# A change to a kernel

A Trainium2 kernel in raw Bass. Each change is traced through the code before it is run; then its result is given, and at the end why.

## The inputs

From the reference program:

~~~python
D_MODEL = 1024
BATCH = 1
SEQ = 512
DEPTH = 2
N_MIXERS = 4
F32 = jnp.float32
ROPE_THETA = 10000.0
DEEPNORM_ALPHA = (2.0 * DEPTH) ** 0.25
DEEPNORM_BETA = (8.0 * DEPTH) ** -0.25
LN_EPS = 1e-5
NEG_INF = -1e30
D_FF = ((8 * D_MODEL + 3 * 256 - 1) // (3 * 256)) * 256
RWKV_HEAD_DIM = 64
RWKV_HEADS = D_MODEL // RWKV_HEAD_DIM
RWKV_LORA_DECAY = 64
RWKV_LORA_ICLR = 64
RWKV_LORA_GATE = 128
RWKV_GN_EPS = 64e-5
GDN_HEAD_DIM = 128
GDN_HEADS = D_MODEL // GDN_HEAD_DIM
GDN_CONV = 4
GDN_CHUNK = 64
GDN_QKV = 3 * GDN_HEADS * GDN_HEAD_DIM
GDN_PROJ = 4 * GDN_HEADS * GDN_HEAD_DIM + 2 * GDN_HEADS
DIFF_HEADS = 8
DIFF_HEAD_DIM = D_MODEL // (2 * DIFF_HEADS)
ATTN_Q_BLOCK = 128
SWA_HEAD_DIM = 64
SWA_Q_HEADS = D_MODEL // SWA_HEAD_DIM
SWA_KV_HEADS = SWA_Q_HEADS // 8
SWA_WINDOW = 128
SWA_QKV = (SWA_Q_HEADS + 2 * SWA_KV_HEADS) * SWA_HEAD_DIM
N_MIXERS_2 = 2
SSD_D_INNER = 2 * D_MODEL
SSD_HEAD_DIM = 64
SSD_N_HEADS = SSD_D_INNER // SSD_HEAD_DIM
SSD_N_GROUPS = 4
def setup_inputs(seed=0):
    out = dict(first_inputs(seed))
    for name, value in second_inputs(seed + 1).items():
        if name != "x":
            out[name + "_2"] = value
    return out
def setup_inputs(seed=0):
    import zlib
    import numpy as np
    out = dict(_drawn_inputs(seed))
    spreads = {}
    factors = {'rwkv_w1': 5.496,
     'rwkv_w2': 5.271,
     'rwkv_a0': 3.896,
     'rwkv_gn_g': 6.497,
     'rwkv_gn_b': 7.539,
     'gdn_norm_g': 6.526,
     'ssd_conv_b_2': 3.652,
     'ssd_d_2': 8.0,
     'ssd_norm_w_2': 4.989,
     'moe_b_router_group_2': 8.0,
     'moe_b_router_expert_2': 8.0}
    for name, (base, spread) in spreads.items():
        noise = np.random.default_rng([zlib.crc32(name.encode()), seed]).standard_normal(out[name].shape)
        drawn = base * np.exp(spread * noise) if base else spread * noise
        out[name] = jnp.asarray(drawn.astype(out[name].dtype))
    for name, factor in factors.items():
        out[name] = (out[name] * factor).astype(out[name].dtype)
    return out
~~~

## The kernel

This version passes the check below. Parts that the changes do not touch are left out, as marked.

~~~python
import concourse.bass as bass
import numpy as np
from concourse import mybir
from concourse.alu_op_type import AluOpType as ALU
from contextlib import ExitStack
F32 = mybir.dt.float32
I32 = mybir.dt.int32
U32 = mybir.dt.uint32
ACT = mybir.ActivationFunctionType
AX = mybir.AxisListType
P = 128
T = 512
# ... lines 13 to 15 left out
BANK = 512
LAYERS = 2
# ... lines 18 to 32 left out
    def sb(self, name, shape, dt=F32):
        return self.stack.enter_context(self.nc.sbuf_tensor(f"{self.name}_{name}", shape, dt))
    def ps(self, name, shape, dt=F32):
        return self.stack.enter_context(self.nc.psum_tensor(f"{self.name}_{name}", shape, dt))
    def sem(self, name):
        s = self.stack.enter_context(self.nc.semaphore(f"{self.name}_{name}"))
        self.sems.append(s)
        return s
# ... lines 41 to 57 left out
        self.tile, self.sem, self.pieces, self.total = tile, sem, pieces, 0
# ... lines 59 to 67 left out
    def __init__(self, k, st, ring, shape, space=None):
# ... lines 69 to 72 left out
        self.first = k.ahead.view([P] + shape)
# ... lines 74 to 96 left out
    def __init__(self, eng, sem, start=0):
        self.eng, self.sem, self.n = eng, sem, start
# ... lines 99 to 102 left out
def accumulate(nc, out, pairs):
    for i, (lhsT, rhs) in enumerate(pairs):
        last = nc.tensor.matmul(out, lhsT, rhs, start=(i == 0), stop=(i == len(pairs) - 1))
    return last
def keep_busy(nc, k, out, n):
    for _ in range(n):
        nc.tensor.matmul(out, k.ident[:, :], k.causal[:, 1, :], start=True, stop=True)
# ... lines 110 to 115 left out
    def __init__(self, nc, k, st, ada_w, ada_b, ga_dram, chunks, sums, per=4):
        self.nc, self.k, self.ga_dram, self.chunks, self.sums = nc, k, ga_dram, chunks, sums
        self.half = self.CW // 2
        self.w = [ada_w[l].rearrange("(k p) n -> p k n", p=P) for l in range(LAYERS)]
        self.b = ada_b
        self.per, self.parts = per, DK // per
        self.ring = st.sb("ada_ring", [P, 2, per, self.CW])
        self.acc, self.bias, self.row = st.sb("ada_acc", [P, self.CW]), st.sb("ada_bias", [P, self.CW]), st.sb("ada_row", [1, self.CW])
# ... lines 124 to 128 left out
        self.rows = 0
# ... lines 130 to 202 left out
    ps = st.ps("ada_sums", [P, BANK])
# ... lines 204 to 206 left out
    parts = (slice(0, HALF), slice(HALF, DK))
    scale, shift = turn
    with Stage(nc, "const") as st:
        rows = [st.sb(f"rows{i}", [P, P]) for i in range(len(tables))]
        sig = st.sb("sig", [P, DK])
        w, acc = st.sb("ada_w", [P, N, DK, CW]), st.sb("ada_acc", [P, N, CW])
        turned, xt, sums = st.ps("turned", [P, len(tables), BANK]), st.ps("xt", [P, 2, BANK]), st.ps("sums", [P, 2, BANK])
        loaded = [st.sem(f"loaded{i}") for i in range(len(tables))]
        w_in = [[st.sem(f"w_in{n}_{half}") for half in range(2)] for n in range(N)]
        ready, turned_done = st.sem("pool_step"), st.sem("turned_done")
# ... lines 217 to 376 left out
        self.nc, self.k, self.ga, self.g, self.b, self.turn, self.out, self.at = nc, k, ga, g, b, turn, out, at
# ... lines 378 to 380 left out
        self.var_done, self.root_done, self.inv_done, self.scaled_done = (st.sem("var_done"), st.sem("root_done"), st.sem("inv_done"),
                                                                          st.sem("scaled_done"))
        self.first_done, self.second_done, self.turned = st.sem("first_half_done"), st.sem("second_half_done"), st.sem("turned")
        self.taken_a, self.taken_d, self.cols_done = st.sem("taken_by_act"), st.sem("taken_by_dve"), st.sem("cols_done")
        self.stored, self.pool_step = st.sem("stored"), st.sem("pool_step")
# ... lines 386 to 390 left out
        scale, shift = self.turn
# ... lines 392 to 399 left out
    def vector_tile(self, step, tt, ys, ready=None, ps=None):
# ... lines 401 to 444 left out
        step = Chain(pool, self.pool_step)
# ... lines 446 to 480 left out
def project_norm_stage(nc, k, name, h, n_k, w, ga_row, ln_g, ln_b, turn, out, at, ahead=True, follow=False):
    RING, PER = 4, 2
# ... lines 483 to 561 left out
    def __init__(self, nc, k, st, name, width, fold=None):
        self.nc, self.k, self.width = nc, k, width
        self.fold = fold if fold is not None else (lambda ap: ap)
        self.ps = st.ps("seven", [P, self.BANKS, BANK])
# ... lines 566 to 568 left out
        self.c11_done, self.c12_done, self.c21_done, self.c22_done = (st.sem(f"{n}_done") for n in ("c11", "c12", "c21", "c22"))
# ... lines 570 to 610 left out
    def first(self, act, n):
        act.wait_ge(self.made, 7 * n + 1)
        if n >= 2:
            act.wait_ge(self.u2_done, n - 1)
        act.activation(self.p1[:, n % 2, :], self.bank(n, self.P1), ACT.Copy).then_inc(self.p1_done, 1)
# ... lines 616 to 680 left out
        for half in range(2):
# ... lines 682 to 720 left out
            both, act_out = st.sb("both", [P, 2, 2, T]), st.sb("act_out", [P, 2, T])
# ... lines 722 to 795 left out
    W = 4 * P
# ... lines 797 to 881 left out
def rwkv_stages(nc, k, p, x, ga_row, ln_g, ln_b, gn_g_row, gn_b_row, turn, out, ada_args):
    with Stage(nc, "rwkv") as outer:
# ... lines 884 to 904 left out
            ps = st.ps("ps", [P, BANKS, BANK])
# ... lines 906 to 1082 left out
        with Stage(nc, "rwkv_rec") as st:
            ITEMS, GR, LEVELS, HB = NC * 4, 4, 7, P // 2
            W = 4 * HB
            N, PHASES = ITEMS // 2, 7
# ... lines 1087 to 1102 left out
            A, B, C_, D_ = range(4)
# ... lines 1104 to 1126 left out
            def item(i, q):
                return 2 * (i - 1) + q // PHASES, q % PHASES
            def parts(n):
                g = n % GR
                return [(side, pair, 2 * g + pair, slice(64 * side, 64 * side + 64)) for pair in range(2) for side in range(2)]
# ... lines 1132 to 1350 left out
                    def take_turned(c):
                        act.wait_ge(s["turn_made"], c + 1)
                        for half in range(2):
                            last = act.activation(bh[:, half * 4:half * 4 + 4, chunk(c)],
                                                  ps[:, A + half, :].rearrange("p (d t) -> p d t", d=4), ACT.Copy)
                        last.then_inc(s["turn_taken"], 1)
# ... lines 1357 to 1488 left out
                                dve.sem_inc(s["s_taken"], 1)
# ... lines 1490 to 1551 left out
def transpose_stage(nc, k, name, jobs):
    with Stage(nc, name) as st:
        ps = st.ps("ps", [P, 4, BANK])
        made, taken_a, taken_d = st.sem("made"), st.sem("taken_by_act"), st.sem("taken_by_dve")
        with nc.Block() as block:
            @block.tensor
            def _(pe):
                for n, (srcs, _) in enumerate(jobs):
                    if n >= 4:
                        pe.wait_ge((taken_a, taken_d)[n % 2], (n - 4) // 2 + 1)
                    for q in range(4):
                        last = nc.tensor.transpose(ps[:, n % 4, q * P:(q + 1) * P], srcs[q], k.ident[:, :])
                    last.then_inc(made, 1)
            @block.scalar
            def _(act):
                for n in range(0, len(jobs), 2):
                    act.wait_ge(made, n + 1)
                    act.activation(jobs[n][1], ps[:, n % 4, :].rearrange("p (a t) -> p a t", a=4), ACT.Copy).then_inc(taken_a, 1)
            @block.vector
            def _(dve):
                for n in range(1, len(jobs), 2):
                    dve.wait_ge(made, n + 1)
                    nc.vector.tensor_copy(jobs[n][1], ps[:, n % 4, :].rearrange("p (a t) -> p a t", a=4)).then_inc(taken_d, 1)
def gdn_stages(nc, k, a, ga_row, ln_g, ln_b, turn, out):
    H, HW = GDN_HEADS, P
    w_in = a["gdn_w_in"][0]
    with Stage(nc, "gdn") as outer:
# ... lines 1579 to 1583 left out
        with Stage(nc, "gdn_proj") as st:
            CW, RING, BANKS = 256, 2, 5
# ... lines 1586 to 1595 left out
            ps, norm = st.ps("ps", [P, BANKS, BANK]), st.ps("norm", [P, 2, BANK])
# ... lines 1597 to 1663 left out
                            nc.tensor.matmul(norm[:, n % 2, :], k.ones[:, :], sq[:, n % 2, :], start=True, stop=True).then_inc(s["norm_done"], 1)
# ... lines 1665 to 1762 left out
        with Stage(nc, "gdn_rec") as st:
            ITEMS, LEVELS, HB, PHASES = NC * 2, 7, P // 2, 7
            N, W = ITEMS // 2, 4 * HB
            A, B, C_, D_ = range(4)
            at = st.sb("at", [P, ITEMS, 4, P])
# ... lines 1768 to 1788 left out
            def item(i, q):
                return 2 * (i - 1) + q // PHASES, q % PHASES
            with nc.Block() as block:
# ... lines 1792 to 1796 left out
                def _(pool):
# ... lines 1798 to 1800 left out
                    for i in range(N):
                        for lv in range(LEVELS - 1):
                            for h in range(2):
# ... lines 1804 to 1814 left out
                                if lv == 1:
                                    part = at[:, 2 * i + h, :, :]
                                    nc.gpsimd.tensor_tensor(part, part, k.causal[:, 1:2, :].to_broadcast([P, 4, P]), ALU.mult).then_inc(s["at_masked"], 1)
                @block.tensor
                def _(pe):
                    spare = px[:, 0, W:W + P]
# ... lines 1821 to 1941 left out
                def _(act):
# ... lines 1943 to 1945 left out
                    def take_turned(c):
                        act.wait_ge(s["turn_made"], c + 1)
                        for half in range(2):
                            last = act.activation(yt[:, half * 4:half * 4 + 4, chunk(c)], ps[:, A + half, :, :], ACT.Copy)
                        last.then_inc(s["turn_taken"], 1)
# ... lines 1951 to 2117 left out
SSD_HEADS, SSD_GROUPS, SSD_INNER = 32, 4, 2048
SSD_EPS = 1e-5
B_NORM_W = CONV * QKV_TILES
def ssd_stages(nc, k, a, ln_g, ln_b, turn, out):
    H, G, E, N, HP = SSD_HEADS, SSD_GROUPS, SSD_HEADS // SSD_GROUPS, P, 64
# ... lines 2123 to 2125 left out
    taps, bias = k.colc, k.colc[:, CONV * SSD_TILES:5 * SSD_TILES]
    with Stage(nc, "ssd") as outer:
        z = outer.sb("z", [P, TT, SSD_INNER])
        with Stage(nc, "ssd_mix") as mix:
            feat, xdt, bt = mix.sb("feat", [P, N_FEAT, T]), mix.sb("xdt", [P, TT, SSD_INNER]), mix.sb("bt", [P, TT, G * N])
            dt, da, cs, e_cs, e_rest, e_last = (mix.sb(n, [P, TT, H]) for n in ("dt", "da", "cs", "e_cs", "e_rest", "e_last"))
            with Stage(nc, "ssd_proj") as st:
                CW, RING, BANKS = 256, 2, 5
                first = SSD_INNER
# ... lines 2135 to 2144 left out
                ps, turned = st.ps("ps", [P, BANKS, BANK]), st.ps("turned", [P, 2, BANK])
# ... lines 2146 to 2149 left out
                rows = lambda r: r[:, :].rearrange("p (a h) -> p a h", a=1).to_broadcast([P, TT, H])
                with nc.Block() as block:
# ... lines 2152 to 2249 left out
                    def _(dve):
# ... lines 2251 to 2254 left out
                        for half in range(2):
                            part = slice(half * 64, (half + 1) * 64)
                            nc.vector.tensor_copy(d_col[part, 0:X_TILES], by_head[part, :, half]).then_inc(s["d_done"], 1)
# ... lines 2258 to 2263 left out
                        nc.vector.scalar_tensor_tensor(da[:, :, :], dt[:, :, :], -1.0, rows(alog_row), ALU.mult, ALU.mult).then_inc(s["da_done"], 1)
# ... lines 2265 to 2278 left out
                        for g_ in range(N_FEAT):
                            convolution(g_)
                            if g_ == 1:
# ... lines 2282 to 2284 left out
                                nc.vector.tensor_tensor(e_rest[:, :, :], e_last[:, :, :], cs[:, :, :], ALU.subtract).then_inc(s["arg_done"], 1)
# ... lines 2286 to 2292 left out
            with Stage(nc, "ssd_scan") as st:
                ITEMS, LAG = NC * G, 5
# ... lines 2295 to 2304 left out
                item = lambda n: (n // G, n % G, n % 2)
                with nc.Block() as block:
# ... lines 2307 to 2319 left out
                    def _(pe):
# ... lines 2321 to 2347 left out
                        for n in range(ITEMS):
# ... lines 2349 to 2352 left out
                            for q in range(4):
                                nc.tensor.matmul(y[:, b, q * P:(q + 1) * P], feat[:, g * 4 + q, t], k.ident[:, :], start=(q == 0), stop=False,
                                                 skip_group_check=True)
# ... lines 2356 to 2382 left out
                    def _(act):
                        def decays(n):
# ... lines 2385 to 2394 left out
                            act.activation(dec[:, b, :, :], dec[:, b, :, :], ACT.Exp, scale=-1.0).then_inc(s["exp_done"], 1)
                        def turned(n):
                            c, g, _ = item(n)
                            act.wait_ge(s["tp_made"], n + 1)
                            for q in range(4):
                                last = act.activation(z[:, c, g * GW + q * P:g * GW + (q + 1) * P], tp[:, q, :], ACT.Copy,
                                                      scale=k.colb[:, B_NORM_W + g * 4 + q:B_NORM_W + g * 4 + q + 1])
# ... lines 2402 to 2417 left out
                    def _(dve):
                        step = Chain(dve, s["dve_step"])
                        def mask(c):
# ... lines 2421 to 2448 left out
                        for n in range(ITEMS):
# ... lines 2450 to 2463 left out
                            dve.wait_ge(s["exp_done"], n + 1)
# ... lines 2465 to 2479 left out
ATT_HEADS, ATT_GROUPS, ATT_HD = 8, 3, 64
ROPE_HALF = 8
ROPE_THETA = 500000.0
STRIDE = 4
NEG = -1e30
def attention_stages(nc, k, a, ln_g, ln_b, turn, out):
    R, G, H = STRIDE, ATT_GROUPS, ATT_HEADS
    HB = H * ATT_HD
    w_qkv = a["attn_w_qkv_2"][0]
    with Stage(nc, "att") as outer:
        kqt = outer.sb("kqt", [P, G, 2, 4, R, P])
        v = outer.sb("v", [P, R, G, HB])
        ot = outer.sb("ot", [P, 4, T])
        with Stage(nc, "att_tok") as tk:
            qk = tk.sb("qk", [P, R, G, 2, HB])
            cos, sin = tk.sb("cos", [P, R, ROPE_HALF]), tk.sb("sin", [P, R, ROPE_HALF])
            with Stage(nc, "att_proj") as st:
                RING, CB, CW = 2, 3 * G, SevenTokens.CW
                PIECES = CB * HB // CW
                space = kqt[:, :, :, :, :, :].rearrange("p g w q r n -> p (g w q r n)")
                ring = Pieces(k, st, RING, [DK, CW], space)
                at = RING * DK * CW
                to = at + 2 * 4 * DK // 2 * P
                seven = SevenTokens(nc, k, st, space[:, at:to].rearrange("p (m s k n) -> p m s k n", m=2, s=4, k=DK // 2),
                                    space[:, to:to + DK * T].rearrange("p (k r n) -> p k r n", k=DK, r=R))
                t1, t2 = st.sb("t1", [P, 2, R, H, ROPE_HALF]), st.sb("t2", [P, 2, R, H, ROPE_HALF])
# ... lines 2506 to 2511 stand in the diff
                C3 = float(np.float32(TWO_PI - C1 - C2))
                ROUND = 12582912.0
                LIM = 3.1415925
                def quarter(n):
                    b, c0 = n // 2, n % 2 * CW
                    tile = v[:, :, b // 3, :] if b % 3 == 2 else qk[:, :, b // 3, b % 3, :]
                    return lambda i, j: tile[:, i:R:2, c0 + j * P:c0 + (j + 1) * P]
                with nc.Block() as block:
                    @block.sync
                    def _(sp):
                        sp.dma_start(pos_i[:, :], a["positions_2"][0].rearrange("(j r) -> j r", r=R)).then_inc(pos_in, 16)
                        for n in range(PIECES):
# ... lines 2524 to 2531 stand in the diff
                            ring.wait(pool, n)
                            seven.sums(pool, n, ring[n])
                        pool.wait_ge(seven.sums_done, 4 * PIECES)
                    @block.tensor
                    def _(pe):
                        for n in range(PIECES):
                            ring.wait(pe, n)
                            if n == 0:
                                pe.wait_ge(seven.x_done, 2)
                            seven.products(pe, n, seven.operands(n, ring[n]))
                    @block.scalar
                    def _(act):
                        seven.by_stride(act)
                        for n in range(PIECES):
                            seven.first(act, n)
                            seven.corner(act, n, quarter(n))
# ... lines 2548 to 2552 left out
                    def _(dve):
                        step = Chain(dve, dstep)
                        def tables():
# ... lines 2556 to 2560 left out
                            step(nc.vector.tensor_tensor(ang[:, :, :], pos[:, :].unsqueeze(2).to_broadcast([P, R, ROPE_HALF]),
                                                         freq[:, :].rearrange("p (a i) -> p a i", a=1).to_broadcast([P, R, ROPE_HALF]), ALU.mult))
# ... lines 2563 to 2572 left out
                        def rotate(b):
                            dve.wait_ge(seven.c11_done, 2 * b + 2)
                            dve.wait_ge(seven.c12_done, 2 * b + 2)
                            dve.wait_ge(tables_done, 2)
                            x = qk[:, :, b // 3, b % 3, :].rearrange("p r (h d) -> p r h d", h=H)
                            xa, xb = x[:, :, :, 0:ROPE_HALF], x[:, :, :, ROPE_HALF:2 * ROPE_HALF]
                            rows = lambda t_: t_[:, :, :].unsqueeze(2).to_broadcast([P, R, H, ROPE_HALF])
                            step(nc.vector.tensor_tensor(t1[:, 0], xa, rows(cos), ALU.mult))
                            step(nc.vector.tensor_tensor(t1[:, 1], xb, rows(sin), ALU.mult))
                            step(nc.vector.tensor_tensor(t2[:, 0], xb, rows(cos), ALU.mult))
                            step(nc.vector.tensor_tensor(t2[:, 1], xa, rows(sin), ALU.mult))
                            step(nc.vector.tensor_tensor(xa, t1[:, 0], t1[:, 1], ALU.subtract))
                            step(nc.vector.tensor_tensor(xb, t2[:, 0], t2[:, 1], ALU.add))
                        seven.once(dve)
                        for n in range(PIECES):
                            seven.combine(dve, n, quarter(n))
                            if n == 0:
# ... lines 2590 to 2732 stand in the diff
ASSIGN = 2 * T
FIRST = 32
MORE = ASSIGN // SLOTS
MAX_BLOCKS = FIRST + MORE
ROUNDS = T // SLOTS
def moe_stages(nc, k, a, l, turn, out):
    E, HID, HK = MOE_EXPERTS, MOE_HIDDEN, MOE_HIDDEN // P
    x_rows, y_rows = k.x_rows[l], k.y_rows[l]
    with Stage(nc, f"moe{l}") as outer:
        gates = outer.sb("gates", [P, TT, 2])
        xi, yi = outer.sb("xi", [P, TT, 2], U32), outer.sb("yi", [P, TT, 2], U32)
# ... lines 2744 to 2753 left out
        with Stage(nc, f"route{l}") as st:
# ... lines 2755 to 2762 left out
            big = st.sb("big", [P, TT, MOE_GROUPS, MOE_PER])
# ... lines 2764 to 2777 left out
            with nc.Block() as block:
# ... lines 2779 to 2784 left out
                def _(pe):
# ... lines 2786 to 2792 left out
                    accumulate(nc, pct[:, :], [(k.ones[:, :], m[:, q, :]) for q in range(TT)]).then_inc(s["counted"], 1)
                @block.scalar
                def _(act):
                    act.wait_ge(s["exp_asked"], 1)
                    act.activation(eg[:, :, :], eg[:, :, :], ACT.Exp).then_inc(s["exp_done"], 1)
                    act.wait_ge(s["exp_asked"], 2)
                    act.activation(ew[:, :], ew[:, :], ACT.Exp).then_inc(s["exp_done"], 1)
                @block.gpsimd
                def _(pool):
                    nc.gpsimd.iota(io[:, :], pattern=[[1, E]], base=0, channel_multiplier=0, allow_small_or_imprecise_dtypes=True).then_inc(s["iota_done"], 1)
                    nc.gpsimd.iota(iom[:, :], pattern=[[1, MOE_PER]], base=-64, channel_multiplier=0, allow_small_or_imprecise_dtypes=True).then_inc(s["iota_done"], 1)
# ... lines 2804 to 2810 left out
                def _(dve):
# ... lines 2812 to 2828 left out
                    dve.sem_inc(s["exp_asked"], 1)
# ... lines 2830 to 2837 left out
                    dve.sem_inc(s["exp_asked"], 1)
# ... lines 2839 to 2844 left out
                    dve.wait_ge(s["exp_done"], 2)
# ... lines 2846 to 2867 left out
                    dve.sem_inc(s["rows_done"], 1)
# ... lines 2869 to 2898 left out
        with Stage(nc, f"experts{l}") as st:
            HALF = D // 2
# ... lines 2901 to 2907 left out
                              st.ps("py", [P, 2, HALF]))
# ... lines 2909 to 2914 left out
            with nc.Block() as block:
                @block.sync
                def _(sp):
                    more = pairs_after_first(sp)
                    def load(i, b, first=False):
# ... lines 2920 to 2923 left out
                        for half in range(2):
                            sp.dma_start(xg[half * SLOTS:(half + 1) * SLOTS, b, :],
                                         x_rows[bass.ds(r0, SLOTS), half * HALF:(half + 1) * HALF]).then_inc(x_in[b], 16)
# ... lines 2927 to 3063 left out
def program(nc, a, out):
    ga_dram = nc.dram_tensor("ga_rows", (LAYERS, 2, D), F32).ap()
    x_rows = [nc.dram_tensor(f"x_rows{l}", (ASSIGN + 2 * SLOTS, D), F32).ap() for l in range(LAYERS)]
    y_rows = [nc.dram_tensor(f"y_rows{l}", (MAX_BLOCKS * SLOTS, D), F32).ap() for l in range(LAYERS)]
    r8 = lambda v: v.rearrange("(t p) -> t p", p=P)
    with Stage(nc, "kept") as kept, ExitStack() as stack:
        sb = lambda name, shape, dt=F32: stack.enter_context(nc.sbuf_tensor(name, shape, dt))
        k = Kept()
        k.x_rows, k.y_rows = x_rows, y_rows
        k.x = sb("x_tok", [P, TT, D])
        k.ut = sb("ut", [P, DK, T + 1])
        k.ident, k.ones, k.per_head = sb("ident", [P, P]), sb("ones", [P, P]), sb("per_head", [P, P])
# ... lines 3076 to 3082 left out
        rows = lambda w: w.rearrange("(k p) n -> p k n", p=P)[:, 0:2, :]
# ... lines 3084 to 3118 left out
        self.w, self.b, self.sem, self.a = tile[:, 0:DK, :], tile[:, DK, :], sem, a
# ... lines 3120 to 3135 left out
    for name, value in inputs.items():
# ... lines 3137 to 3145 left out
~~~

## The check

Each version is built for the chip and then run in the instruction-level simulator with its race detector on. The run must end, and the outputs must be finite and agree with the reference within bounds. A version can fail by a data race, a semaphore race, a deadlock, NaN or inf, wrong values, a read of memory that it has not written, or a refusal by the build. The simulator fills memory that was never written with NaN and refuses most reads of bytes that still belong to an earlier tile.

## Change 1, to the kernel above

~~~diff
--- before.py
+++ after.py
@@ -2506,6 +2506,8 @@
                 pos_i, pos = st.sb("pos_i", [P, R], I32), st.sb("pos", [P, R])
                 freq, ang, turns = st.sb("freq", [P, ROPE_HALF]), st.sb("ang", [P, R, ROPE_HALF]), st.sb("turns", [P, R, ROPE_HALF])
                 pos_in, dstep, ready, tables_done = st.sem("pos_in"), st.sem("dve_step"), st.sem("ready"), st.sem("tables_done")
+                v_out, v_back = st.sem("v_out"), st.sem("v_back")
+                spare = k.x_rows[LAYERS - 1][0:T, 0:HB]
                 TWO_PI = 2 * np.pi
                 C1 = float(np.float32(6.28125))
                 C2 = float(np.float32(np.round((TWO_PI - C1) * 2 ** 21) / 2 ** 21))
@@ -2524,8 +2526,16 @@
                             if ring.reused(n) is not None:
                                 sp.wait_ge(seven.made, 7 * (ring.reused(n) + 1))
                             ring.load(sp, n, w_qkv[:, n * CW:(n + 1) * CW].rearrange("(k p) n -> p k n", p=P))
+                            if n == 9:
+                                for done in (seven.c11_done, seven.c12_done, seven.c21_done, seven.c22_done):
+                                    sp.wait_ge(done, 6)
+                                sp.dma_start(spare.rearrange("(n r) c -> n r c", r=R), v[:, :, 0, :]).then_inc(v_out, 16)
+                            if n == 12:
+                                sp.wait_ge(v_out, 16)
+                                sp.dma_start(v[:, :, 0, :], spare.rearrange("(t p) c -> p t c", p=P)).then_inc(v_back, 16)
                         k.ahead.next(sp)
                         sp.wait_ge(pos_in, 16)
+                        sp.wait_ge(v_back, 16)
                     @block.gpsimd
                     def _(pool):
                         for n in range(PIECES):
@@ -2590,143 +2600,230 @@
                                 tables()
                             if n % 2 and n // 2 % 3 != 2:
                                 rotate(n // 2)
-            transpose_stage(nc, k, "att_turn", [([qk[:, r, g, w, q * P:(q + 1) * P] for q in range(4)], kqt[:, g, w, :, r, :])
+            transpose_stage(nc, k, "att_turn", [([qk[:, r, g, w, q * P:(q + 1) * P] for q in range(4)],
+                                                    kqt[:, g, w, :, :, :].rearrange("p q r n -> p q (r n)")[:, :, r:T:R] if g == 0 else
+                                                    kqt[:, g, w, :, r, :])
                                                 for g in range(G) for w in range(2) for r in range(R)])
         with Stage(nc, "att_core") as st:
-            KEYS = T + 2 * P
-            m0, m12 = st.sb("m0", [P, R, R, P]), st.sb("m12", [P, 2, P])
+            DEEP, PER, HALVES = 3, 8, 2
+            NP = H // 2
+            ITEMS = PER * NP
+            LAG = 13
+            W = 2 * P
+            SCALE = ATT_HD ** -0.5
+            mask = st.sb("mask", [P, 3, HALVES, W])
             apart = st.sb("apart", [P, P], I32)
-            DEEP = 3
-            s_ = st.sb("s", [P, DEEP, KEYS])
-            pr = st.sb("pr", [P, DEEP, KEYS])
-            pt = st.sb("pt", [P, 2, 6, P])
-            top, ntop, l, rl = (st.sb(n, [P, DEEP]) for n in ("top", "ntop", "l", "rl"))
-            psc = st.ps("psc", [P, 2, 2, BANK])
+            s_ = st.sb("s", [P, DEEP, HALVES, W])
+            pr = st.sb("pr", [P, 2, PER, HALVES, W])
+            pt = st.sb("pt", [P, 2, 4, P])
+            stat, rows = st.sb("stat", [P, 2, R, 64]), st.sb("rows", [P, T])
+            ntop, fac = st.sb("ntop", [P, DEEP, HALVES]), st.sb("fac", [P, 2, 2, R, 2])
+            big, part, whole = st.sb("big", [P, 2, R, 2]), st.sb("part", [P, 2, 2, R, 2]), st.sb("whole", [P, 2, 2, R, 2])
+            psc = st.ps("psc", [P, DEEP, HALVES, W])
             pst = st.ps("pst", [P, 2, BANK])
             pso = st.ps("pso", [P, 2, BANK])
-            names = ("pool_step", "apart_done", "bits_done", "masks_done", "s_made", "s_taken", "max_done", "exp_done", "inv_done", "norm_done",
-                     "t_made", "t_taken", "o_made", "o_taken", "dve_step")
+            pss = st.ps("pss", [P, BANK])
+            names = ("pool_step", "apart_done", "bits_done", "masks_done", "s_made", "s_taken", "max_done", "exp_done", "norm_done",
+                     "t_made", "t_taken", "o_made", "o_taken", "dve_step", "stat_clear", "stat_turned", "rows_taken", "stat_back",
+                     "part_asked", "part_done", "fac_done")
             s = {n: st.sem(n) for n in names}
-            ITEMS = R * H
-            SCALE = ATT_HD ** -0.5
+            def item(n):
+                hp, j = n // PER, n % PER
+                return hp, j // 4, j % 4 // 2 * 2, j % 2
+            def sums_of(hp, kind, i0, hh, which):
+                c = kind * 32 + hh * 2 + which
+                return stat[:, hp % 2, i0:i0 + 2, c:c + 1]
+            whole_tile = lambda w, q: kqt[:, 0, w, q, :, :].rearrange("p r n -> p (r n)")
             with nc.Block() as block:
                 @block.gpsimd
                 def _(pool):
                     step = Chain(pool, s["pool_step"])
+                    step(nc.gpsimd.memset(mask[:, :, :, :], 0.0))
                     nc.gpsimd.iota(apart[:, :], pattern=[[-1, P]], base=T, channel_multiplier=1).then_inc(s["apart_done"], 1)
-                    step(nc.gpsimd.memset(m0[:, :, :, :], 0.0))
-                    for base, sign in ((0, 1), (P, -1)):
-                        step(nc.gpsimd.affine_select(out=m0[:, :, :, :], in_=m0[:, :, :, :], compare_op=ALU.is_ge, fill=NEG, base=base,
-                                                     pattern=[[sign, R], [-sign, R], [-4 * sign, P]], channel_multiplier=4 * sign))
-                    step(nc.gpsimd.memset(m12[:, 0, :], 0.0))
+                    step(nc.gpsimd.affine_select(out=mask[:, 0, 0, :], in_=mask[:, 0, 0, :], compare_op=ALU.is_ge, fill=NEG, base=0,
+                                                 pattern=[[-1, W]], channel_multiplier=1))
+                    band = mask[:, :, :, :].rearrange("p a h n -> p (a h) n")[:, 1:4, :]
+                    for base, sign in ((P, 1), (0, -1)):
+                        step(nc.gpsimd.affine_select(out=band, in_=band, compare_op=ALU.is_ge, fill=NEG, base=base,
+                                                     pattern=[[0, 3], [-sign, W]], channel_multiplier=sign))
                     pool.wait_ge(s["bits_done"], 1)
-                    for w in range(2):
-                        step(nc.gpsimd.affine_select(out=m12[:, w, :], in_=m12[:, w, :], compare_op=ALU.is_ge, fill=NEG, base=0,
-                                                     pattern=[[-1, P]], channel_multiplier=1))
+                    past = mask[:, 2, :, :].rearrange("p h (g n) -> p (h g) n", g=2)
+                    step(nc.gpsimd.affine_select(out=past, in_=past, compare_op=ALU.is_ge, fill=NEG, base=0,
+                                                 pattern=[[0, 4], [-1, P]], channel_multiplier=1))
                     pool.sem_inc(s["masks_done"], 1)
                     for n in range(ITEMS):
-                        b = n % DEEP
-                        pool.wait_ge(s["inv_done"], n + 1)
-                        nc.gpsimd.tensor_scalar(pr[:, b, :], pr[:, b, :], rl[:, b:b + 1], None, ALU.mult).then_inc(s["norm_done"], 1)
+                        hp, kind, i0, hh = item(n)
+                        pool.wait_ge(s["fac_done"], hp + 1)
+                        for a in range(HALVES):
+                            half = pr[:, hp % 2, n % PER, a, :]
+                            last = nc.gpsimd.tensor_scalar(half, half, fac[:, hp % 2, kind, i0 + a, hh:hh + 1], None, ALU.mult)
+                        last.then_inc(s["norm_done"], 1)
                 @block.tensor
                 def _(pe):
                     def scores(n):
-                        r, h, b = n // H, n % H, n % 2
-                        f, q = slice(64 * (h % 2), 64 * (h % 2) + 64), h // 2
+                        hp, kind, i0, hh = item(n)
+                        f = slice(64 * hh, 64 * hh + 64)
+                        if n >= DEEP:
+                            pe.wait_ge(s["s_taken"], n - DEEP + 1)
+                        for a in range(HALVES):
+                            i = i0 + a
+                            if kind == 0:
+                                k0 = max(i - 1, 0) * P
+                                last = nc.tensor.matmul(psc[:, n % DEEP, a, :], whole_tile(0, hp)[f, i * P:(i + 1) * P],
+                                                        whole_tile(1, hp)[f, k0:k0 + W], start=True, stop=True)
+                            else:
+                                for g in (1, 2):
+                                    last = nc.tensor.matmul(psc[:, n % DEEP, a, (g - 1) * P:g * P], kqt[f, g, 0, hp, i, :],
+                                                            kqt[f, g, 1, hp, i, :], start=True, stop=True)
+                        last.then_inc(s["s_made"], 1)
+                    def turn_stats(hp):
+                        pe.wait_ge(s["stat_clear"], 1)
+                        pe.wait_ge(s["exp_done"], PER * (hp + 1))
+                        if hp:
+                            pe.wait_ge(s["fac_done"], hp)
+                        for i in range(R):
+                            last = nc.tensor.matmul(pss[0:36, i * P:(i + 1) * P], stat[:, hp % 2, i, 0:36], k.ident[:, :], start=True, stop=True)
+                        last.then_inc(s["stat_turned"], 1)
+                    def turn_back(hp):
+                        pe.wait_ge(s["rows_taken"], 2 * (hp + 1))
+                        for i in range(R):
+                            nc.tensor.matmul(pss[:, 16 + 4 * i:20 + 4 * i], rows[0:36, i:T:R], k.ident[0:36, 0:4], start=True, stop=True)
+                            last = nc.tensor.matmul(pss[:, 4 * i:4 * i + 4], rows[0:36, i * P:(i + 1) * P], k.ident[0:36, 32:36],
+                                                    start=True, stop=True)
+                        last.then_inc(s["stat_back"], 1)
+                    def turn_probs(n):
+                        hp = n // PER
+                        pe.wait_ge(s["norm_done"], n + 1)
                         if n >= 2:
-                            pe.wait_ge(s["s_taken"], n - 1)
-                        nc.tensor.matmul(psc[:, b, 0, :], kqt[f, 0, 0, q, r, :], kqt[f, 0, 1, q, :, :], start=True, stop=True)
-                        for g in (1, 2):
-                            last = nc.tensor.matmul(psc[:, b, 1, (g - 1) * P:g * P], kqt[f, g, 0, q, r, :], kqt[f, g, 1, q, r, :], start=True, stop=True)
-                        last.then_inc(s["s_made"], 1)
-                    def turn_probs(n):
-                        if n % 2 == 0:
-                            keep_busy(nc, k, pso[:, (max(n, 1) - 1) // 2 % 2, P:2 * P], 4 if n else 18)
-                        pe.wait_ge(s["norm_done"], n + 1)
-                        if n:
-                            pe.wait_ge(s["t_taken"], n)
-                        for m in range(6):
-                            last = nc.tensor.transpose(pst[:, m // 4, (m % 4) * P:(m % 4 + 1) * P], pr[:, n % DEEP, m * P:(m + 1) * P], k.ident[:, :])
+                            pe.wait_ge(s["t_taken"], n - 1)
+                        flat = pr[:, hp % 2, n % PER, :, :].rearrange("p h n -> p (h n)")
+                        for m in range(4):
+                            last = nc.tensor.transpose(pst[:, n % 2, m * P:(m + 1) * P], flat[:, m * P:(m + 1) * P], k.ident[:, :])
                         last.then_inc(s["t_made"], 1)
-                    for n in range(DEEP):
-                        if n == 2:
-                            keep_busy(nc, k, pso[:, 0, P:2 * P], 16)
-                        scores(n)
-                    turn_probs(0)
-                    for n in range(ITEMS):
-                        r, h, b = n // H, n % H, n % 2
-                        f = slice(64 * (h % 2), 64 * (h % 2) + 64)
-                        if n + DEEP < ITEMS:
-                            scores(n + DEEP)
-                        if n + 1 < ITEMS:
-                            turn_probs(n + 1)
+                    def outputs(n):
+                        hp, kind, i0, hh = item(n)
+                        f, h = slice(64 * hh, 64 * hh + 64), 2 * hp + hh
                         pe.wait_ge(s["t_taken"], n + 1)
-                        if n >= 4 and n % 2 == 0:
-                            pe.wait_ge(s["o_taken"], n // 2 - 1)
-                        accumulate(nc, pso[f, (n // 2) % 2, 0:P],
-                                   [(v[:, (m if m < 4 else r), max(0, m - 3), h * ATT_HD:(h + 1) * ATT_HD], pt[:, b, m, :]) for m in range(6)]
-                                   ).then_inc(s["o_made"], 1)
+                        if hp >= 2 and n % PER == 0:
+                            pe.wait_ge(s["o_taken"], hp - 1)
+                        for a in range(HALVES):
+                            i = i0 + a
+                            for c in range(1 if kind == 0 and i == 0 else 2):
+                                if kind == 0:
+                                    value, at = v[:, max(i - 1, 0) + c, 0, h * ATT_HD:(h + 1) * ATT_HD], slice(i * P, (i + 1) * P)
+                                else:
+                                    value, at = v[:, i, 1 + c, h * ATT_HD:(h + 1) * ATT_HD], slice(i, T, R)
+                                last = nc.tensor.matmul(pso[f, hp % 2, at], value, pt[:, n % 2, 2 * a + c, :],
+                                                        start=(kind == 0 and i == 0), stop=(kind == 1 and i == R - 1 and c == 1),
+                                                        skip_group_check=True)
+                        last.then_inc(s["o_made"], 1)
+                    for i in range(ITEMS + LAG + 1):
+                        if i < ITEMS:
+                            scores(i)
+                            if i < LAG:
+                                keep_busy(nc, k, pso[:, 1, 0:P], 2 if i >= DEEP else 8)
+                        if i >= PER + 2 and (i - 2) % PER == 0 and i <= ITEMS + 2:
+                            turn_stats((i - 2) // PER - 1)
+                        if i >= PER + 3 and (i - 3) % PER == 0 and i <= ITEMS + 3:
+                            turn_back((i - 3) // PER - 1)
+                        if LAG <= i < ITEMS + LAG:
+                            turn_probs(i - LAG)
+                        if i >= LAG + 1:
+                            outputs(i - LAG - 1)
                 @block.scalar
                 def _(act):
                     def exponents(n):
-                        b = n % DEEP
+                        hp, kind, i0, hh = item(n)
                         act.wait_ge(s["max_done"], n + 1)
-                        if n >= DEEP:
-                            act.wait_ge(s["t_made"], n - DEEP + 1)
-                        act.activation(pr[:, b, :], s_[:, b, :], ACT.Exp, bias=ntop[:, b:b + 1], scale=SCALE, accum_out=l[:, b:b + 1]).then_inc(s["exp_done"], 1)
+                        if n >= 2 * PER:
+                            act.wait_ge(s["t_made"], n - 2 * PER + 1)
+                        l = sums_of(hp, kind, i0, hh, 1)
+                        for a in range(HALVES):
+                            last = act.activation(pr[:, hp % 2, n % PER, a, :], s_[:, n % DEEP, a, :], ACT.Exp, bias=ntop[:, n % DEEP, a:a + 1],
+                                                  scale=SCALE, accum_out=l[:, a, :])
+                        last.then_inc(s["exp_done"], 1)
+                    def parts(hp):
+                        act.wait_ge(s["part_asked"], hp + 1)
+                        act.activation(part[:, :, :, :, :], part[:, :, :, :, :], ACT.Exp, scale=SCALE).then_inc(s["part_done"], 1)
                     def take_turned(n):
-                        b = n % 2
                         act.wait_ge(s["t_made"], n + 1)
                         if n >= 2:
                             act.wait_ge(s["o_made"], n - 1)
-                        act.activation(pt[:, b, 0:4, :], pst[:, 0, :].rearrange("p (a t) -> p a t", a=4), ACT.Copy)
-                        act.activation(pt[:, b, 4:6, :], pst[:, 1, 0:2 * P].rearrange("p (a t) -> p a t", a=2), ACT.Copy).then_inc(s["t_taken"], 1)
-                    for n in range(DEEP - 1):
-                        exponents(n)
-                    for n in range(ITEMS):
-                        if n + DEEP - 1 < ITEMS:
-                            exponents(n + DEEP - 1)
-                        take_turned(n)
+                        act.activation(pt[:, n % 2, :, :], pst[:, n % 2, :].rearrange("p (a t) -> p a t", a=4), ACT.Copy).then_inc(s["t_taken"], 1)
+                    act.wait_ge(s["stat_clear"], 1)
+                    for i in range(ITEMS + LAG):
+                        if i < ITEMS:
+                            exponents(i)
+                        if i >= PER + 2 and (i - 2) % PER == 0 and i <= ITEMS + 2:
+                            parts((i - 2) // PER - 1)
+                        if i >= LAG:
+                            take_turned(i - LAG)
                 @block.vector
                 def _(dve):
                     step = Chain(dve, s["dve_step"])
+                    step(nc.vector.memset(rows[:, :], 0.0))
+                    nc.vector.memset(stat[:, :, :, :], 0.0).then_inc(s["stat_clear"], 1)
+                    dve.wait_ge(s["stat_clear"], 1)
                     dve.wait_ge(s["apart_done"], 1)
                     step(nc.vector.tensor_scalar(apart[:, :], apart[:, :], 3, None, ALU.bitwise_and))
-                    step(nc.vector.tensor_scalar(m12[:, 1, :], apart[:, :], 0.0, None, ALU.is_equal))
-                    step(nc.vector.tensor_scalar(m12[:, 1, :], m12[:, 1, :], -1.0, -NEG, ALU.add, ALU.mult))
+                    dve.wait_ge(s["pool_step"], 1)
+                    for a in range(HALVES):
+                        step(nc.vector.tensor_scalar(mask[:, 2, a, P:W], apart[:, :], 0.0, None, ALU.is_equal))
+                    bits = mask[:, 2, :, P:W]
+                    step(nc.vector.tensor_scalar(bits, bits, -1.0, -NEG, ALU.add, ALU.mult))
                     dve.sem_inc(s["bits_done"], 1)
                     dve.wait_ge(s["masks_done"], 1)
                     def first(n):
-                        r, b, d = n // H, n % 2, n % DEEP
+                        hp, kind, i0, hh = item(n)
+                        d = n % DEEP
                         dve.wait_ge(s["s_made"], n + 1)
                         if n >= DEEP:
                             dve.wait_ge(s["exp_done"], n - DEEP + 1)
-                        step(nc.vector.tensor_tensor(s_[:, d, 0:T], psc[:, b, 0, :], m0[:, r, :, :].rearrange("p a b -> p (a b)"), ALU.add))
-                        nc.vector.tensor_tensor(s_[:, d, T:KEYS], psc[:, b, 1, 0:2 * P], m12[:, :, :].rearrange("p a b -> p (a b)"), ALU.add).then_inc(s["s_taken"], 1)
+                        nc.vector.tensor_tensor(s_[:, d, :, :], psc[:, d, :, :], mask[:, 2 if kind else i0 // 2, :, :], ALU.add).then_inc(s["s_taken"], 1)
                         dve.wait_ge(s["s_taken"], n + 1)
-                        step(nc.vector.tensor_reduce(top[:, d:d + 1], s_[:, d, :], AX.X, ALU.max))
-                        nc.vector.tensor_scalar(ntop[:, d:d + 1], top[:, d:d + 1], -SCALE, None, ALU.mult).then_inc(s["max_done"], 1)
-                    def inverse_sum(n):
-                        d = n % DEEP
-                        dve.wait_ge(s["exp_done"], n + 1)
-                        if n >= DEEP:
-                            dve.wait_ge(s["norm_done"], n - DEEP + 1)
-                        nc.vector.reciprocal(rl[:, d:d + 1], l[:, d:d + 1]).then_inc(s["inv_done"], 1)
-                    def take_pair(n):
-                        r, h = n // H, n % H
-                        dve.wait_ge(s["o_made"], n + 1)
-                        nc.vector.tensor_copy(ot[:, h // 2, r:T:R], pso[:, (n // 2) % 2, 0:P]).then_inc(s["o_taken"], 1)
-                    for n in range(DEEP):
-                        first(n)
-                    inverse_sum(0)
-                    for n in range(ITEMS):
-                        if n + 1 < ITEMS:
-                            inverse_sum(n + 1)
-                        if n + DEEP < ITEMS:
-                            first(n + DEEP)
-                        if n >= 2 and n % 2 == 0:
-                            take_pair(n - 1)
-                    take_pair(ITEMS - 1)
+                        top = sums_of(hp, kind, i0, hh, 0).rearrange("p i x -> p (i x)")
+                        step(nc.vector.tensor_reduce(top, s_[:, d, :, :], AX.X, ALU.max))
+                        nc.vector.tensor_scalar(ntop[:, d, :], top, -SCALE, None, ALU.mult).then_inc(s["max_done"], 1)
+                    def take_rows(hp):
+                        dve.wait_ge(s["stat_turned"], hp + 1)
+                        nc.vector.tensor_copy(rows[0:4, :], pss[0:4, :]).then_inc(s["rows_taken"], 1)
+                        nc.vector.tensor_copy(rows[32:36, :].rearrange("p (n r) -> p r n", r=R),
+                                              pss[32:36, :].rearrange("p (r n) -> p r n", r=R)).then_inc(s["rows_taken"], 1)
+                    def both(hp, which):
+                        own = stat[:, hp % 2, :, :].rearrange("p i (g x) -> p g i x", g=2)[:, :, :, which:4:2]
+                        other = pss[:, 0:32].rearrange("p (g i x) -> p g i x", g=2, i=R)[:, :, :, which:4:2]
+                        return own, other
+                    def ask_parts(hp):
+                        dve.wait_ge(s["stat_back"], hp + 1)
+                        own, other = both(hp, 0)
+                        step(nc.vector.tensor_tensor(big[:, :, :, :], own, other, ALU.max))
+                        step(nc.vector.tensor_tensor(part[:, 0], own, big[:, :, :, :], ALU.subtract))
+                        step(nc.vector.tensor_tensor(part[:, 1], other, big[:, :, :, :], ALU.subtract))
+                        dve.sem_inc(s["part_asked"], 1)
+                    def factors(hp):
+                        dve.wait_ge(s["part_done"], hp + 1)
+                        own, other = both(hp, 1)
+                        step(nc.vector.tensor_tensor(whole[:, 0], own, part[:, 0], ALU.mult))
+                        step(nc.vector.tensor_tensor(whole[:, 1], other, part[:, 1], ALU.mult))
+                        step(nc.vector.tensor_tensor(big[:, :, :, :], whole[:, 0], whole[:, 1], ALU.add))
+                        step(nc.vector.reciprocal(big[:, :, :, :], big[:, :, :, :]))
+                        if hp >= 2:
+                            dve.wait_ge(s["norm_done"], PER * (hp - 1))
+                        nc.vector.tensor_tensor(fac[:, hp % 2], part[:, 0], big[:, :, :, :], ALU.mult).then_inc(s["fac_done"], 1)
+                    def take_outputs(hp):
+                        dve.wait_ge(s["o_made"], PER * (hp + 1))
+                        nc.vector.tensor_copy(ot[:, hp, :], pso[:, hp % 2, :]).then_inc(s["o_taken"], 1)
+                    for i in range(ITEMS + LAG + 2):
+                        if i < ITEMS:
+                            first(i)
+                        if i >= PER + 1 and (i - 1) % PER == 0 and i <= ITEMS + 1:
+                            take_rows((i - 1) // PER - 1)
+                        if i >= PER + 2 and (i - 2) % PER == 0 and i <= ITEMS + 2:
+                            ask_parts((i - 2) // PER - 1)
+                        if i >= PER + 3 and (i - 3) % PER == 0 and i <= ITEMS + 3:
+                            factors((i - 3) // PER - 1)
+                        if i >= PER + LAG + 1 and (i - LAG - 1) % PER == 0:
+                            take_outputs((i - LAG - 1) // PER - 1)
         project_norm_stage(nc, k, "att_norm", ot, 4, a["attn_w_o_2"][0], None, ln_g, ln_b, turn, out, LAYERS * 2 + 2)
 MOE_GROUPS, MOE_PER, MOE_EXPERTS, MOE_HIDDEN = 4, 8, 32, 512
 SLOTS = 64
~~~

### Trace

1. Inventory, in diff order.
- att_proj setup: semaphores `v_out`, `v_back`; `spare` = rows 0:512, columns 0:512 of DRAM `x_rows[1]`.
- att_proj sync: at n=9 stores `v[:, :, 0, :]`, at n=12 reloads it in block order, with a final wait.
- att_turn: group 0 of `kqt` is written at columns `r:T:R`.
- att_core: new tiles `mask, s_, pr, pt, stat, rows, ntop, fac, big, part, whole`; PSUM `psc, pst, pso, pss`; 32 items (8 per head pair), LAG 13, 21 semaphores, four rewritten queues.

2. Space. `psc` is 3 slots of 2·256 fp32, 3 banks. With `pst` 2, `pso` 2 and `pss` 1 the total is 8, as many as the old 4+2+2. SBUF for the core is about 54 KiB: `pr` 32768 B, `mask` 6144, `s_` 6144, `pt` 4096, `stat` and `rows` 2048 each. The projection stage held `qk` (49152 B) plus `t1`/`t2` (4096 B) plus the SevenTokens buffers beside the same outer tiles, so the new size is of a kind already fitted. The full total cannot be formed.

3. Can the store of v read too early? Group 0's v is b=2, pieces 4 and 5. `sp.wait_ge(done, 6)` on all four corners covers pieces 0..5 if each counts once per piece, as `rotate`'s `2 * b + 2` indicates for c11 and c12. The increments of c21 and c22 are in left-out lines. Later pieces write v groups 1 and 2, other bytes. Piece 9 is already loaded, so the wait blocks nothing it needs.

4. The reload. The store puts partition n, residue r at row 4n+r. `(t p) c -> p t c` gives v[p,t] token 128t+p. `sp.wait_ge(v_out, 16)` orders both the DRAM read-after-write and the SBUF overwrite; `v_back` is awaited before the stage ends. The Trainium skill's DMA page asks for exactly this full completion count. `x_rows[1]` is MoE scratch of the other stage; the borrowed rows lie below ASSIGN.

5. att_turn. Transposed column n of residue r goes to 4n+r, so group 0 is in token order. ACT and DVE write interleaved 4-byte columns (r even against r odd), disjoint elements; `whole_tile` reads them after the stage.

6. Masks. Old rule: 0 ≤ q−k ≤ 128. For i=0, `p - n >= 0` over 256 keys. For i≥1, key = 128(i−1)+n, so q−k = 128+p−n; the two selects give ≥0 and n≥p, i.e. ≤128. Flattened entries 1:4 are [0][1],[1][0],[1][1], matching index `i0 // 2` and half. Entry 2 holds causal in g=0 and causal plus apart&3 in g=1. Does DVE's write collide with Pool's memset or band? `dve.wait_ge(s["pool_step"], 1)` follows the memset, the band is other bytes, and `past` waits for `bits_done`.

7. Scores. `scores(3)` waits for s_taken 1, so bank 0 has been read. kind 1 writes columns 0:128 and 128:256 of each half; nothing accumulates, so repeated starts are harmless. `first(3)` waits for exp_done 1 before rewriting `s_` and `ntop`. The add has one PSUM input. `sums_of(...).rearrange("p i x -> p (i x)")` merges step 64 count 2 with a dimension of size 1; the element addresses are well defined, though the builder's merge code is not printed.

8. Stats. Columns are kind·32+hh·2+which; the rest are zero from `stat_clear`, awaited by ACT and PE. `turn_stats` gives pss[0:36]. Rows 4:32 of `rows` are zero from the memset, so the 36-row product adds 0·0. `rows[32:36]` is reordered to token 4n+r; selecting ident 32:36 by block gives kind 1 sums for kind 0 queries at columns 4i, and ident 0:4 with `i:T:R` gives kind 0 sums at 16+4i. `both` reads g=0 at 0:16 and g=1 at 16:32: the correct partner. Copies start at partitions 0 and 32.

9. Factor: exp(own−big)/(l_own·e_own + l_other·e_other), with SCALE applied in `parts`. This equals one softmax over all keys, as before. `big` and `part` are read by the unchained fac multiply; can the next `ask_parts` overwrite them? Its stat_back follows `turn_stats`, which waits for fac_done hp, so it is ordered.

10. Reuse of `stat[0]` by n=16: DVE passed `factors(0)` at i=11, and stat_turned 1 covers the PE read. `fac[0]` at hp=2 waits norm_done 8. `pr` at n=16 waits t_made 1. `pss` at hp=1 waits fac_done 1. `rows` is overwritten only after stat_turned 2, which is behind that same wait. Pool's reads of `pr` follow exp_done 8(hp+1) through the stats chain, and its second scaling finishes on each core after that core's first.

11. Deadlock, first pair. DVE i=9 stops in `take_rows(0)`, having given s_taken 10. PE reaches i=10: `scores(10)` needs 8, `turn_stats(0)` needs exp_done 8, both available. PE i=11: `scores(11)` needs 9; `turn_back(0)` needs rows_taken 2. DVE i=10: `first(10)` has s_made 11, then stat_back. ACT i=10: exp needs max_done 11, then `parts(0)`. DVE i=11: `factors(0)`. PE i=13 needs norm_done 1, present via fac_done 1.

12. Middle: DVE i=17 gives max_done 18 and then waits for stat_turned 2. PE i=17 `outputs(3)` needs t_taken 4, ACT i=16, whose exp(16) has max_done 17 and t_made 1. PE i=18 gives stat_turned before its probabilities. `outputs(4)` needs t_taken 5 from ACT i=17, whose exp has max_done 18; then PE i=19 gives stat_back before `turn_probs(6)`. No cycle.

13. Last: `turn_stats(3)` i=34, `turn_back(3)` i=35, ACT `parts(3)` i=34, DVE `factors(3)` i=35, `turn_probs(31)` i=44, `outputs(31)` i=45, `take_outputs(3)` i=46 in range(47). `outputs(24)` at i=38 needs o_taken 2, given at DVE i=30.

14. Output accumulation. Does one head's start clear the other's bits? The PSUM page of the Trainium skill limits the clear to the bank and the quadrants written; hh 0 uses partitions 0:64, hh 1 64:128. Start occurs once per head (kind 0, i=0, c=0). Blocks 1..3 find clear bits and overwrite; kind 1 finds all 512 columns set and adds. Slot 2a+c of `pt` matches key block max(i−1,0)+c. For i=0 the omitted second slot is fully masked. `keep_busy` leaves bank 1 before its start at i=22. `pst` and `pt` waits (t_taken n−1, o_made n−1) free the right slots.

15. Weighing. No printed line yields a race, cycle or wrong value. The riskiest new access is the shared `pss` bank, closed by `fac_done`, `rows_taken` and `stat_back`. Remaining doubt lies in the unprinted c21/c22 counts, the size-1 merge and the SBUF total. The forecast is a pass.

Verdict before the run: it passes the check (chance of passing: 78 in 100).

### Result

The version passed the check. It also gave the right result on a Trainium2 chip.

## Why change 1 passed

A near version failed with a data race:

~~~text
PsumBankConflict: PSUM bank conflict (core 0): PE WRITE(att_core_pss) and the earlier PE WRITE(att_core_pss) both use PSUM bank 7, partitions 0-31, and nothing orders them: the earlier instruction is PE instruction #11237 and engine PE is only synchronized with PE instructions through #11232. PSUM collision: two Tensor Engine matmuls from different row tiles (stationary operands at SBUF partitions 0 and 32, tiling mode 32x128) write the same PSUM bank quadrant (partitions 0-127 and 0-127) without ordering. The PE array runs different row tiles of one tiling mode concurrently; on trn2 this is NRT error 1004 (PSUM_COLLISION) at 4 or more fp32 columns per matmul and silently wrong sums at 1-2 c [cut]
~~~

From that version to this one:

~~~diff
--- before.py
+++ after.py
@@ -2688,6 +2688,6 @@
                         pe.wait_ge(s["rows_taken"], 2 * (hp + 1))
                         for i in range(R):
-                            nc.tensor.matmul(pss[:, 16 + 4 * i:20 + 4 * i], rows[0:4, i:T:R], k.ident[0:4, 0:4], start=True, stop=True)
-                            last = nc.tensor.matmul(pss[:, 4 * i:4 * i + 4], rows[32:36, i * P:(i + 1) * P], k.ident[32:36, 32:36],
+                            nc.tensor.matmul(pss[:, 16 + 4 * i:20 + 4 * i], rows[0:36, i:T:R], k.ident[0:36, 0:4], start=True, stop=True)
+                            last = nc.tensor.matmul(pss[:, 4 * i:4 * i + 4], rows[0:36, i * P:(i + 1) * P], k.ident[0:36, 32:36],
                                                     start=True, stop=True)
                         last.then_inc(s["stat_back"], 1)
@@ -2762,4 +2762,5 @@
                 def _(dve):
                     step = Chain(dve, s["dve_step"])
+                    step(nc.vector.memset(rows[:, :], 0.0))
                     nc.vector.memset(stat[:, :, :, :], 0.0).then_inc(s["stat_clear"], 1)
                     dve.wait_ge(s["stat_clear"], 1)
~~~

The place that could most easily have broken is `turn_back`. Its eight matmuls write `pss` with no wait between them. `rows_taken` comes before all of them and `stat_back` after, so neither orders one against another.

The near version fed them alternately from `rows[0:4, ...]` and `rows[32:36, ...]`. The message names "stationary operands at SBUF partitions 0 and 32, tiling mode 32x128", writing the same bank quadrant unordered. The rule is that different row tiles of one tiling mode may not write one PSUM bank × quadrant at once; disjoint columns do not help. It comes from the message and from the Trainium skill's PSUM page.

This version uses `rows[0:36, ...]` with `k.ident[0:36, 0:4]` and `k.ident[0:36, 32:36]`. Every operand starts at partition 0 and spans the same 36 rows, so two different row tiles no longer meet.

The wider contraction takes in rows 4:32, which `take_rows` never writes. `step(nc.vector.memset(rows[:, :], 0.0))` fills them. Without it, the products would read memory that this version has not written into `rows`, which fails the check (not run). The identity's zeros remove the other kind's four rows.

`scores` does alternate start partitions 0 and 64 by `hh`, but consecutive items use different `psc` slots of one bank each, and reuse waits for `s_taken`.

The trace in hindsight. The forecast was right, but no step asked about row tiles. Step 8 came nearest: it found rows 4:32 zeroed by the memset and the 36-row product harmless, without asking why 36 rows are used.

Step 15, "closed by `fac_done`, `rows_taken` and `stat_back`", is false for the real risk: those order `turn_back` as a whole, not its eight products, which the common start partition protects.

Step 2, "about 54 KiB": the tiles total 54232 B, about 53 KiB.

Step 3, "Piece 9 is already loaded": `ring.load` has only issued it.

Step 3's c21 and c22 counts rested on left-out lines; step 2's full total and step 7's size-1 merge were also left open. The build settles the total and that the merge is accepted; the passing run fits the counts.

To carry over. When small matmuls of one tiling mode from different SBUF start partitions write one PSUM bank × quadrant, check the row tile of each and what orders them, since disjoint columns and queue order do not suffice. If a contraction is widened to share a start partition, check that every added row is written first.
